# Order of the Vector engine's work within one turn of the combined prompt and paged stick-breaking attention loop

A Trainium2 kernel in raw Bass, reviewed for correctness before it was run.

## The reference

~~~python
import jax, jax.numpy as jnp
from jax import lax
import numpy as np
D_MODEL = 1024
BATCH = 1
SEQ = 512
DEPTH = 2
DEC_BATCH = 8
DEC_SEQ = 4
PAST_LEN = 2048
PAGE_SIZE = 128
N_META = 16
BLOCK = 128
META_PAD = BLOCK - N_META
CHUNK_A = 128
CHUNK_C = 64
H_A = 4
DK_A = 128
DV_A = 128
H_B = 8
DH_B = 64
H_C = 4
DK_C = 128
DV_C = 256
GATE_RANK = 16
GATE_TAU = 16.0
SB_BIAS_INIT = -6.5
D_FF = 4 * D_MODEL
N_EVEN = (DEPTH + 1) // 2
N_ODD = DEPTH // 2
MIX_EVEN = H_A * DV_A + H_B * DH_B
MIX_ODD = H_C * DV_C
EVEN_SPLITS = (H_A * DK_A, H_A * DK_A, H_A * DV_A, H_A * DV_A, H_A, H_A, H_B * DH_B, H_B * DH_B, H_B * DH_B)
ODD_SPLITS = (H_C * DK_C, H_C * DK_C, H_C * DV_C, H_C * DV_C, GATE_RANK)
EVEN_IN = sum(EVEN_SPLITS)
ODD_IN = sum(ODD_SPLITS)
EPS = 1e-6
kernel_name = "hybrid_mlstm_stickbreak_gla_decode_step"
f32 = jnp.float32
def _rms(x, g):
    xf = x.astype(f32)
    y = xf * lax.rsqrt(jnp.mean(xf * xf, axis=-1, keepdims=True) + EPS)
    return (y * g.astype(f32)).astype(x.dtype)
def _head_rms(h, g, n_heads):
    shp = h.shape
    hf = h.astype(f32).reshape(shp[:-1] + (n_heads, shp[-1] // n_heads))
    hf = hf * lax.rsqrt(jnp.mean(hf * hf, axis=-1, keepdims=True) + EPS)
    return hf.reshape(shp) * g.astype(f32)
def _split(x, sizes):
    out, off = [], 0
    for s in sizes:
        out.append(x[..., off:off + s])
        off += s
    return out
def _heads(t, h):
    return t.reshape(t.shape[:-1] + (h, t.shape[-1] // h))
def _to_chunks(x, c):
    B, L, H = x.shape[:3]
    rest = x.shape[3:]
    x = x.reshape((B, L // c, c, H) + rest)
    return x.transpose((1, 0, 3, 2) + tuple(range(4, x.ndim)))
def _from_chunks(y):
    nc, B, H, c, d = y.shape
    return y.transpose(1, 0, 3, 2, 4).reshape(B, nc * c, H, d)
def _mlstm_chunked(q, k, v, log_i, log_f, C0, n0, m0, chunk):
    xs = tuple(_to_chunks(a.astype(f32), chunk) for a in (q, k, v, log_i, log_f))
    causal = jnp.tril(jnp.ones((chunk, chunk), bool))
    def step(carry, inp):
        C, n, m = carry
        qc, kc, vc, ic, fc = inp
        b = jnp.cumsum(fc, axis=-1)
        d_log = jnp.where(causal, b[..., :, None] - b[..., None, :] + ic[..., None, :], -jnp.inf)
        inter = b + m[..., None]
        m_t = jnp.maximum(inter, jnp.max(d_log, axis=-1))
        s = jnp.einsum('bhtk,bhsk->bhts', qc, kc) * jnp.exp(d_log - m_t[..., None])
        w_inter = jnp.exp(inter - m_t)
        num = w_inter[..., None] * jnp.einsum('bhtk,bhkv->bhtv', qc, C) + jnp.einsum('bhts,bhsv->bhtv', s, vc)
        den = w_inter * jnp.einsum('bhtk,bhk->bht', qc, n) + jnp.sum(s, axis=-1)
        h = num / jnp.maximum(jnp.abs(den), jnp.exp(-m_t))[..., None]
        b_last = b[..., -1]
        g = b_last[..., None] - b + ic
        m_new = jnp.maximum(b_last + m, jnp.max(g, axis=-1))
        w_k = jnp.exp(g - m_new[..., None])
        w_d = jnp.exp(b_last + m - m_new)
        C_new = w_d[..., None, None] * C + jnp.einsum('bhs,bhsk,bhsv->bhkv', w_k, kc, vc)
        n_new = w_d[..., None] * n + jnp.einsum('bhs,bhsk->bhk', w_k, kc)
        return (C_new, n_new, m_new), h
    (C, n, m), hs = lax.scan(step, (C0.astype(f32), n0.astype(f32), m0.astype(f32)), xs)
    return _from_chunks(hs), C, n, m
def _gla_chunked(q, k, v, log_g, S0, chunk):
    xs = tuple(_to_chunks(a.astype(f32), chunk) for a in (q, k, v, log_g))
    causal = jnp.tril(jnp.ones((chunk, chunk), bool))
    def step(S, inp):
        qc, kc, vc, gc = inp
        b = jnp.cumsum(gc, axis=2)
        o_inter = jnp.einsum('bhtk,bhkv->bhtv', qc * jnp.exp(b), S)
        rel = jnp.where(causal[:, :, None], b[:, :, :, None, :] - b[:, :, None, :, :], -jnp.inf)
        a = jnp.einsum('bhtk,bhsk,bhtsk->bhts', qc, kc, jnp.exp(rel))
        o = o_inter + jnp.einsum('bhts,bhsv->bhtv', a, vc)
        b_last = b[:, :, -1]
        S_new = jnp.exp(b_last)[..., None] * S + jnp.einsum('bhsk,bhsv->bhkv', kc * jnp.exp(b_last[:, :, None, :] - b), vc)
        return S_new, o
    S, os_ = lax.scan(step, S0.astype(f32), xs)
    return _from_chunks(os_), S
def _stick_breaking(q, k, v, mask, bias):
    z = jnp.einsum('bthd,bshd->bhts', q.astype(f32), k.astype(f32)) * (DH_B ** -0.5) + bias.astype(f32)[None, :, None, None]
    log_stay = jnp.where(mask, jax.nn.log_sigmoid(-z), 0.0)
    after = lax.cumsum(log_stay, axis=3, reverse=True)
    after = jnp.concatenate([after[..., 1:], jnp.zeros_like(after[..., :1])], axis=-1)
    w = jnp.where(mask, jnp.exp(jax.nn.log_sigmoid(z) + after), 0.0)
    return jnp.einsum('bhts,bshd->bthd', w, v.astype(f32))
def _sb_prompt(q, k, v, valid, bias):
    B, L, H, d = q.shape
    nb = L // BLOCK
    qb = q.reshape(B, nb, BLOCK, H, d).transpose(1, 0, 2, 3, 4)
    pos = jnp.arange(L)
    def one(args):
        q_blk, blk = args
        t_pos = blk * BLOCK + jnp.arange(BLOCK)
        mask = (pos[None, :] < t_pos[:, None]) & valid[None, :]
        return _stick_breaking(q_blk, k, v, mask, bias)
    out = lax.map(one, (qb, jnp.arange(nb)))
    return out.transpose(1, 0, 2, 3, 4).reshape(B, L, H, d)
def _even_proj(xn, w_in, b_gate):
    q_a, k_a, v_a, o_a, i_a, f_a, q_b, k_b, v_b = _split(xn @ w_in, EVEN_SPLITS)
    log_i = i_a.astype(f32) + b_gate[:H_A].astype(f32)
    log_f = jax.nn.log_sigmoid(f_a.astype(f32) + b_gate[H_A:].astype(f32))
    return (_heads(q_a, H_A), _heads(k_a, H_A) * (DK_A ** -0.5), _heads(v_a, H_A), o_a, log_i, log_f,
            _heads(q_b, H_B), _heads(k_b, H_B), _heads(v_b, H_B))
def _even_out(h_a, o_a, h_b, g_head, w_out, dt):
    B, L = h_a.shape[:2]
    y_a = _head_rms(h_a.reshape(B, L, -1), g_head, H_A) * jax.nn.sigmoid(o_a.astype(f32))
    y = jnp.concatenate([y_a, h_b.reshape(B, L, -1)], axis=-1).astype(dt)
    return y @ w_out
def _odd_proj(xn, w_in, w_gate_up, b_gate_up):
    q, k, v, r, g_down = _split(xn @ w_in, ODD_SPLITS)
    log_g = jax.nn.log_sigmoid((g_down @ w_gate_up).astype(f32) + b_gate_up.astype(f32)) / GATE_TAU
    return _heads(q, H_C) * (DK_C ** -0.5), _heads(k, H_C), _heads(v, H_C), r, _heads(log_g, H_C)
def _odd_out(o, r, g_head, w_out, dt):
    B, L = o.shape[:2]
    y = _head_rms(o.reshape(B, L, -1), g_head, H_C) * jax.nn.silu(r.astype(f32))
    return y.astype(dt) @ w_out
def _mlp(x, w_up, w_down):
    h = jax.nn.relu(x @ w_up)
    return (h * h) @ w_down
def setup_inputs(seed: int = 0) -> dict:
    key = jax.random.key(seed)
    ks = jax.random.split(key, 24)
    n_pages = PAST_LEN // PAGE_SIZE
    n_pool = (DEC_BATCH * n_pages * 5) // 4
    nrm = jax.random.normal
    page_table = jax.random.permutation(ks[8], n_pool)[:DEC_BATCH * n_pages].reshape(DEC_BATCH, n_pages).astype(jnp.int32)
    b_gate_even = jnp.concatenate([0.1 * nrm(ks[12], (N_EVEN, H_A)), 3.0 + 0.1 * nrm(ks[13], (N_EVEN, H_A))], axis=-1)
    return {
        "x_prompt": nrm(ks[0], (BATCH, SEQ, D_MODEL), f32),
        "x_sample": nrm(ks[1], (DEC_BATCH, DEC_SEQ, D_MODEL), f32),
        "cache_sb_k": nrm(ks[2], (N_EVEN, n_pool, PAGE_SIZE, H_B, DH_B), f32),
        "cache_sb_v": nrm(ks[3], (N_EVEN, n_pool, PAGE_SIZE, H_B, DH_B), f32),
        "state_mlstm_c": nrm(ks[4], (N_EVEN, DEC_BATCH, H_A, DK_A, DV_A), f32),
        "state_mlstm_n": nrm(ks[5], (N_EVEN, DEC_BATCH, H_A, DK_A), f32),
        "state_mlstm_m": nrm(ks[6], (N_EVEN, DEC_BATCH, H_A), f32),
        "state_gla_s": 0.1 * nrm(ks[7], (N_ODD, DEC_BATCH, H_C, DK_C, DV_C), f32),
        "page_table": page_table,
        "meta_tokens": nrm(ks[9], (N_META, D_MODEL), f32),
        "norm_gains": 1.0 + 0.02 * nrm(ks[10], (DEPTH, 4, D_MODEL), f32),
        "w_in_even": nrm(ks[11], (N_EVEN, D_MODEL, EVEN_IN), f32) * D_MODEL ** -0.5,
        "b_gate_even": b_gate_even,
        "b_sb_even": SB_BIAS_INIT + 0.3 * nrm(ks[23], (N_EVEN, H_B), f32),
        "g_head_even": 1.0 + 0.02 * nrm(ks[14], (N_EVEN, H_A * DV_A), f32),
        "w_out_even": nrm(ks[15], (N_EVEN, MIX_EVEN, D_MODEL), f32) * MIX_EVEN ** -0.5,
        "w_in_odd": nrm(ks[16], (N_ODD, D_MODEL, ODD_IN), f32) * D_MODEL ** -0.5,
        "w_gate_up_odd": nrm(ks[17], (N_ODD, GATE_RANK, H_C * DK_C), f32) * GATE_RANK ** -0.5,
        "b_gate_up_odd": 0.1 * nrm(ks[18], (N_ODD, H_C * DK_C), f32),
        "g_head_odd": 1.0 + 0.02 * nrm(ks[19], (N_ODD, H_C * DV_C), f32),
        "w_out_odd": nrm(ks[20], (N_ODD, MIX_ODD, D_MODEL), f32) * MIX_ODD ** -0.5,
        "w_up": nrm(ks[21], (DEPTH, D_MODEL, D_FF), f32) * D_MODEL ** -0.5,
        "w_down": nrm(ks[22], (DEPTH, D_FF, D_MODEL), f32) * D_FF ** -0.5,
    }
def reference(x_prompt, x_sample, cache_sb_k, cache_sb_v, state_mlstm_c, state_mlstm_n, state_mlstm_m, state_gla_s,
              page_table, meta_tokens, norm_gains, w_in_even, b_gate_even, b_sb_even, g_head_even, w_out_even,
              w_in_odd, w_gate_up_odd, b_gate_up_odd, g_head_odd, w_out_odd, w_up, w_down):
    dt = x_prompt.dtype
    B = x_prompt.shape[0]
    DB, T = x_sample.shape[:2]
    pad = jnp.zeros((B, META_PAD, D_MODEL), dt)
    meta = jnp.broadcast_to(meta_tokens.astype(dt)[None], (B, N_META, D_MODEL))
    hp = jnp.concatenate([pad, meta, x_prompt], axis=1)
    Lp = hp.shape[1]
    valid = jnp.arange(Lp) >= META_PAD
    hs = x_sample
    p_k, p_v, p_c, p_n, p_m, p_s = [], [], [], [], [], []
    s_k, s_v, s_c, s_n, s_m, s_s = [], [], [], [], [], []
    for layer in range(DEPTH):
        g = norm_gains[layer]
        xpn = _rms(hp, g[0])
        xsn = _rms(hs, g[0])
        if layer % 2 == 0:
            e = layer // 2
            qa, ka, va, oa, li, lf, qb, kb, vb = _even_proj(xpn, w_in_even[e], b_gate_even[e])
            li = jnp.where(valid[None, :, None], li, -jnp.inf)
            lf = jnp.where(valid[None, :, None], lf, 0.0)
            ha, C, n, m = _mlstm_chunked(qa, ka, va, li, lf,
                                         jnp.zeros((B, H_A, DK_A, DV_A), f32), jnp.zeros((B, H_A, DK_A), f32),
                                         jnp.zeros((B, H_A), f32), CHUNK_A)
            hb = _sb_prompt(qb, kb, vb, valid, b_sb_even[e])
            mix_p = _even_out(ha, oa, hb, g_head_even[e], w_out_even[e], dt)
            p_k.append(kb[:, META_PAD:])
            p_v.append(vb[:, META_PAD:])
            p_c.append(C)
            p_n.append(n)
            p_m.append(m)
            qa, ka, va, oa, li, lf, qb, kb, vb = _even_proj(xsn, w_in_even[e], b_gate_even[e])
            ha, C, n, m = _mlstm_chunked(qa, ka, va, li, lf, state_mlstm_c[e], state_mlstm_n[e], state_mlstm_m[e], T)
            k_past = cache_sb_k[e][page_table].reshape(DB, -1, H_B, DH_B)
            v_past = cache_sb_v[e][page_table].reshape(DB, -1, H_B, DH_B)
            P = k_past.shape[1]
            k_all = jnp.concatenate([k_past, kb.astype(k_past.dtype)], axis=1)
            v_all = jnp.concatenate([v_past, vb.astype(v_past.dtype)], axis=1)
            mask = jnp.arange(P + T)[None, :] < (P + jnp.arange(T))[:, None]
            hb = _stick_breaking(qb, k_all, v_all, mask, b_sb_even[e])
            mix_s = _even_out(ha, oa, hb, g_head_even[e], w_out_even[e], dt)
            s_k.append(kb)
            s_v.append(vb)
            s_c.append(C)
            s_n.append(n)
            s_m.append(m)
        else:
            o_i = layer // 2
            q, k, v, r, lg = _odd_proj(xpn, w_in_odd[o_i], w_gate_up_odd[o_i], b_gate_up_odd[o_i])
            k = jnp.where(valid[None, :, None, None], k, 0.0)
            lg = jnp.where(valid[None, :, None, None], lg, 0.0)
            o, S = _gla_chunked(q, k, v, lg, jnp.zeros((B, H_C, DK_C, DV_C), f32), CHUNK_C)
            mix_p = _odd_out(o, r, g_head_odd[o_i], w_out_odd[o_i], dt)
            p_s.append(S)
            q, k, v, r, lg = _odd_proj(xsn, w_in_odd[o_i], w_gate_up_odd[o_i], b_gate_up_odd[o_i])
            o, S = _gla_chunked(q, k, v, lg, state_gla_s[o_i], T)
            mix_s = _odd_out(o, r, g_head_odd[o_i], w_out_odd[o_i], dt)
            s_s.append(S)
        hp = hp + _rms(mix_p.astype(dt), g[1])
        hs = hs + _rms(mix_s.astype(dt), g[1])
        hp = hp + _rms(_mlp(_rms(hp, g[2]), w_up[layer], w_down[layer]).astype(dt), g[3])
        hs = hs + _rms(_mlp(_rms(hs, g[2]), w_up[layer], w_down[layer]).astype(dt), g[3])
    y_prompt = hp[:, META_PAD + N_META:]
    return (y_prompt, hs,
            jnp.stack(p_k), jnp.stack(p_v), jnp.stack(p_c), jnp.stack(p_n), jnp.stack(p_m), jnp.stack(p_s),
            jnp.stack(s_k), jnp.stack(s_v), jnp.stack(s_c), jnp.stack(s_n), jnp.stack(s_m), jnp.stack(s_s))
_drawn_inputs = setup_inputs
def setup_inputs(seed=0):
    import zlib
    import numpy as np
    out = dict(_drawn_inputs(seed))
    spreads = {}
    factors = {}
    for name, (base, spread) in spreads.items():
        noise = np.random.default_rng([zlib.crc32(name.encode()), seed]).standard_normal(out[name].shape)
        drawn = base * np.exp(spread * noise) if base else spread * noise
        out[name] = __import__('jax').numpy.asarray(drawn.astype(out[name].dtype))
    for name, factor in factors.items():
        out[name] = (out[name] * factor).astype(out[name].dtype)
    return out
~~~

## The kernel before

This version passed the check below.

Parts that the change does not touch are left out, as marked.

~~~python
from contextlib import ExitStack
import numpy as np
import concourse.bass as bass
from concourse import mybir
D = 1024
P = 128
KB = D // P
SEQ, N_META, DEC_B, DEC_T = 512, 16, 8, 4
N_SAMP = DEC_B * DEC_T
N_TOK = SEQ + N_SAMP + N_META
HALF = N_TOK // 2
N_TILE = SEQ // P
SAMP0, META0 = SEQ, SEQ + N_SAMP
T4 = N_SAMP + N_META
H_A, H_B, H_C = 4, 8, 4
DH_B = 64
DV_C = 256
N_PAGES = 16
D_FF = 4 * D
EPS = 1e-6
N_EVEN_BLK = 28
QA, KA, VA, OA, QB, KBB, VB = range(0, 28, 4)
N_ODD_BLK = 24
QC, KC, VC, RC = 0, 4, 8, 16
SLAB_TILES = 16
SLAB = SLAB_TILES * P
MLP_GROUPS = D_FF // 512
S_EVEN, S_OUT, S_MLP, S_ODD = 14, 4, 4 * MLP_GROUPS, 12
SLAB0 = {"even": 0, "out0": 14, "mlp0": 18, "odd": 50, "out1": 62, "mlp1": 66}
N_SLABS = 98
NEG = -1e30
C_ID, C_ONE, C_U, C_NEG, C_NEG4, C_SBM, C_SEL, C_SEQM = 0, 128, 256, 384, 512, 560, 688, 1200
C_NEWM = 1208
C_HEAD, C_QRY = C_NEWM + 32, C_NEWM + 40
C_END = C_QRY + DEC_T
# ... lines 36 to 82 left out
def build(nc, x, weights, w_gate, w_gdn, w_gup, k_cache, v_cache, pages, c_in, gla_in, m_in, gains, g_even, g_odd,
# ... lines 84 to 86 left out
    ALU, ACT = mybir.AluOpType, mybir.ActivationFunctionType
    ctx = ExitStack()
    with ctx:
# ... lines 90 to 92 left out
        def sem(name):
            return ctx.enter_context(nc.semaphore(name))
        ROW = N_TOK * 4
# ... lines 96 to 137 left out
        ps = ctx.enter_context(nc.psum_tensor("ps", [P, 8, 512], f32))
        wg = at("wg", o_pj, [P, KB, 40])
        rows = at("rows", o_xn, [H_A, 8, N_TOK])
        R_B, R_M, R_RM, R_W, R_A, R_WK, R_T, R_RST = range(8)
# ... lines 142 to 166 left out
        PG = N_PAGES // 4
        GB = PG * 4 * P * 4
        ROWN = 4 * DEC_B
# ... lines 170 to 187 left out
        WZ = 1280
        WA = WZ + SEQ + N_META
# ... lines 190 to 207 left out
        KOFF = [0, 512, 896, 1152]
        own = None
        NAMES = """rout mout xld cld out hi lo used pj_done pj_act pj_dve gate gate_ev up_done dn_done
# ... lines 211 to 215 left out
        S = {n: sem(n) for n in NAMES}
        def expv(act, out, in_, **k):
            return act.activation(out, in_, ACT.Exp, **k)
        RAW = [sem("raw0"), sem("raw1")]
        CREDIT = 16
# ... lines 221 to 236 left out
        NS = {"even": S_EVEN, "out0": S_OUT, "odd": S_ODD, "out1": S_OUT}
        PJ0 = {"even": 0, "out0": S_EVEN, "odd": S_EVEN + S_OUT, "out1": S_EVEN + S_OUT + S_ODD}
        COLS = [slice(0, HALF), slice(HALF, N_TOK)]
# ... lines 240 to 314 left out
        def mlp_act(act, L):
            s0, d0, u0 = SLAB0[f"mlp{L}"], 128 * L + CREDIT, 64 * L
            def group(g, last=False):
# ... lines 318 to 332 left out
                split_hi(act, g * 2 + (s0 + 2) // 2, 1)
                if not last:
                    act.wait_ge(S["dn_done"], g * 16 + (d0 + 8))
                    split_hi(act, g * 2 + (s0 + 4) // 2, 0)
# ... lines 337 to 340 left out
        def mlp_dve(dve, L):
            s0, d0, u0 = SLAB0[f"mlp{L}"], 128 * L + CREDIT, 64 * L
            own.link(dve.memset(pj[:, 0:8, :], 0.0))
            def group(g, last=False):
# ... lines 345 to 355 left out
                for par in range(2):
                    if par == 1 and not last:
                        split_lo(dve, g * 2 + (s0 + 4) // 2, 0)
                    for h in range(2):
# ... lines 360 to 369 left out
        def norm_act(act, n, src, split=None, after=None, first=False):
            for h in range(2):
                m = 2 * n + h
                if after is not None:
                    act.wait_ge(S["n_h"], after + h + 1)
                act.activation(xn[:, :, COLS[h]], src[:, :, COLS[h]], ACT.Square).then_inc(S["n_sq"], 1)
# ... lines 376 to 378 left out
            for h in range(2):
# ... lines 380 to 384 left out
                act.activation(rstd[:, h], rstd[:, h], ACT.Exp, scale=-0.5).then_inc(S["n_rs"], 1)
            if split is not None:
                for h in range(2):
                    act.wait_ge(S["n_xn"], 2 * split + h + 1)
# ... lines 389 to 452 left out
        def rows_dve(dve):
            R = lambda k: rows[:, k, :]
# ... lines 455 to 507 left out
        W_, A_, WK_, EM_ = range(4)
# ... lines 509 to 527 left out
        def mlstm_dve(dve):
            def turn(i, last):
# ... lines 530 to 569 left out
                dve.tensor_tensor(hn[:, :, :], hx[:, :, 0:P],
                                  rec[:, :].rearrange("p (c o) -> p c o", o=1).to_broadcast([P, 5, P]), ALU.mult)\
                   .then_inc(S["m_hn"], 1)
                if not last:
                    head_dve(dve, i + 1)
                dve.wait_ge(S["m_rs"], i + 1)
# ... lines 576 to 633 left out
        def mlstm_pe(pe):
            q = qkv[:, 0, :]
            tile = lambda a, c: a[:, P * c:P * c + (P if c < 4 else T4)]
            def turn(i, last):
# ... lines 638 to 661 left out
                mm.then_inc(S["m_it"], 1)
                if not last:
                    start_pe(pe, i + 1)
                pe.wait_ge(S["m_y"], i + 1)
# ... lines 666 to 729 left out
        KLD = [sem(f"kld{g}") for g in range(4)]
        VLD = [sem(f"vld{g}") for g in range(4)]
        N_POOL = k_cache.shape[0]
# ... lines 733 to 799 left out
        def page_exp(act, i, u):
            act.wait_ge(S["b_t"], i * 2 + (u + 1))
            act.activation(lg[:, u % 2], lg[:, u % 2], ACT.Exp).then_inc(S["b_w"], 1)
        def page_z_dve(dve, i, u):
            dve.tensor_copy(sg[0:N_SAMP, :, 0:1].rearrange("p (b c) o -> p b (c o)", c=8),
                            spn[:, :].rearrange("p (b s c) -> p b s c", s=DEC_B, c=8)
                            [:, :, bass.ds(i * 2 + u, 1), :].rearrange("p b s c -> p b (s c)"))
            dve.wait_ge(S["b_l"], i * 2 + (u + 1))
            zt = ps[:, 6, :].rearrange("p (a c) -> p a c", c=ROWN)
            dve.scalar_tensor_tensor(zg[:, :, :], zt, 0.0, lg[:, u % 2], ALU.min, ALU.subtract)
            own.link(dve.scalar_tensor_tensor(sg[:, :, 1:].rearrange("p c a -> p a c"), zt, 0.0, lg[:, u % 2],
                                              ALU.max, ALU.add))
            f2 = lambda a: a[:, :, :].rearrange("p c a -> p (c a)")
            dve.tensor_tensor_scan(f2(ssg), f2(smk), f2(sg), 0.0, ALU.mult, ALU.add).then_inc(S["b_sp"], 1)
        def page_sub(dve, i, u):
            dve.wait_ge(S["b_A"], i * 2 + (u + 1))
            dve.tensor_tensor(lg[:, u % 2], zg[:, :, :], ps[:, 6, :].rearrange("p (c a) -> p a c", a=N_PAGES), ALU.subtract)\
               .then_inc(S["b_t"], 1)
        def own_heads_dve(dve, i, u):
            dve.wait_ge(S["v_used"], i * 8 + (4 * u + 8))
            dve.tensor_tensor(outm[:, :].rearrange("p (h d) -> p h d", d=DH_B), ps[:, 7, :]
                              .rearrange("p (h d) -> p h d", d=DH_B),
                              cst[:, C_HEAD:C_HEAD + H_B].rearrange("p (h o) -> p h o", o=1)
                              .to_broadcast([P, H_B, DH_B]), ALU.mult).then_inc(S["b_om"], 1)
        def page_out(dve, i, u):
            for r, c in ((0, 0), (64, 4)):
                ins = dve.tensor_tensor(pj[r:r + 64, QB:QB + 4, bass.ds(i * (2 * DEC_T) + (SAMP0 + DEC_T * u), DEC_T)],
                                        ps[r:r + 64, 7, 0:16].rearrange("p (b c) -> p b c", c=DEC_T),
                                        osn[r:r + 64, :].rearrange("p (b s c) -> p b s c", s=DEC_B, c=8)
                                        [:, :, bass.ds(i * 2 + u, 1), c:c + 4].rearrange("p b s c -> p b (s c)"), ALU.add)
            ins.then_inc(S["b_ev"], 1)
        WID = [SEQ - P * k for k in range(4)]
        ZB = [(0, 0), (1, 0), (2, 0), (2, 256)]
        META = slice(WZ, WZ + SEQ)
        METAQ = slice(WZ + SEQ, WA)
        def pair_dve(dve, i, u):
            blk = lambda b: pj[:, bass.ds(i + (b + u // 2), 1), :].rearrange("p a n -> p (a n)")
            dve.tensor_copy(bh[:, :], bsb[:, bass.ds(i * 2 + u, 2)])
            dve.tensor_copy(kP[:, :], blk(KBB))
            dve.tensor_copy(vF[:, :], blk(VB))
            for j in range(2):
                r = 64 * j
                ins = dve.tensor_copy(qz[r:r + 64, j, :],
                                      pj[r:r + 64, bass.ds(i + (QB + u // 2), 1), :].rearrange("p a n -> p (a n)"))
            ins.then_inc(S["a_in"], 1)
        def values_pe(pe, i, u):
            if u:
                pe.wait_ge(S["b_ev"], i * 2 + (u + 1))
            for c in range(4):
                pe.transpose(ps[:, 4, P * c:P * c + P], vF[:, P * c:P * c + P], ident)
            pe.transpose(ps[0:N_META, 7, 384:512], vF[:, META0:N_TOK], ident).then_inc(S["v_tr"], 1)
        def values_dve(dve, i, u):
            dve.wait_ge(S["v_tr"], i + (u // 2 + 1))
            dve.tensor_copy(vP[:, 0:4, :], ps[:, 4, :].rearrange("p (c n) -> p c n", n=P))
            dve.tensor_copy(vP[0:N_META, 4, :], ps[0:N_META, 7, 384:512]).then_inc(S["v_ev"], 1)
        def pz_pe(pe, i, u):
            j = u % 2
            if j == 0:
                pe.wait_ge(S["a_in"], i + (u // 2 + 1))
            if u:
                pe.wait_ge(S["a_t"], i * 2 + u)
            for k in range(4):
                b, c = ZB[k]
                pe.matmul(ps[:, b, c:c + WID[k]], kP[:, P * k:P * k + P], qz[:, j, P * k:SEQ], start=True, stop=True)
            pe.matmul(ps[0:N_META, 3, 0:SEQ], kP[:, META0:N_TOK], qz[:, j, 0:SEQ], start=True, stop=True)
            pe.matmul(ps[0:N_META, 1, 384:400], kP[:, META0:N_TOK], qz[:, j, META0:N_TOK], start=True, stop=True)\
              .then_inc(S["a_z"], 1)
        def pz_act(act, i, u):
            j = u % 2
            act.wait_ge(S["a_z"], i * 2 + (u + 1))
            c = DH_B ** -0.5
            for dst, src in ((z[:, 0:512], ps[:, 0, :]), (z[:, 512:896], ps[:, 1, 0:384]), (z[:, 896:WZ], ps[:, 2, 0:384])):
                ins = act.activation(dst, src, ACT.Identity, scale=c, bias=bh[:, j:j + 1])
            for dst, src in ((z[0:N_META, META], ps[0:N_META, 3, :]), (z[0:N_META, METAQ], ps[0:N_META, 1, 384:400])):
                ins = act.activation(dst, src, ACT.Identity, scale=c, bias=bh[0:N_META, j:j + 1])
            ins.then_inc(S["a_x2"], 1)
        def psoft_act(act, i, u):
            if u:
                act.wait_ge(S["a_v"], i * 2 + u)
            act.wait_ge(S["a_x2"], i * 10 + (5 * u + 1))
            softplus_act(act, z[:, 0:WZ], lz[:, 0:WZ], S["a_x2"], i * 10 + (5 * u + 1)).then_inc(S["a_l"], 1)
            softplus_act(act, z[0:N_META, WZ:WA], lz[0:N_META, WZ:WA], S["a_x2"], i * 10 + (5 * u + 3)).then_inc(S["a_l"], 1)
        FULL = [(slice(0, P), slice(0, WZ)), (slice(0, N_META), slice(WZ, WA))]
        def diag_mask(dve, buf, meta):
            for k in range(4):
                dve.tensor_tensor(buf[:, KOFF[k]:KOFF[k] + P], buf[:, KOFF[k]:KOFF[k] + P], strict, ALU.mult)
            return dve.tensor_tensor(meta, buf[0:N_META, METAQ], strict[0:N_META, 0:N_META], ALU.mult)
        def psp_dve(dve, i, j):
            for n, (r, c) in enumerate(FULL):
                dve.wait_ge(S["a_l"], i * 4 + (2 * j + n + 1))
                own.link(dve.scalar_tensor_tensor(sp[r, c], z[r, c], 0.0, lz[r, c], ALU.max, ALU.add))
                own.link(dve.scalar_tensor_tensor(z[r, c], z[r, c], 0.0, lz[r, c], ALU.min, ALU.subtract))
            diag_mask(dve, sp, sp[0:N_META, METAQ]).then_inc(S["a_sp"], 1)
        def suffixes_pe(pe, i, j):
            pe.wait_ge(S["a_sp"], i * 2 + (j + 1))
            for k in range(4):
                b, c = ZB[k]
                pe.matmul(ps[:, b, c:c + WID[k]], after, sp[:, KOFF[k]:KOFF[k] + WID[k]], start=True, stop=k == 3)
                for l in range(k + 1, 4):
                    o_ = P * (l - k)
                    pe.matmul(ps[:, b, c + o_:c + WID[k]], ones, sp[:, KOFF[l]:KOFF[l] + WID[l]], start=False, stop=l == 3)
            pe.matmul(ps[0:N_META, 3, 0:SEQ], after[0:N_META, 0:N_META], sp[0:N_META, META], start=True, stop=False)
            for l in range(4):
                pe.matmul(ps[0:N_META, 3, P * l:SEQ], ones[:, 0:N_META], sp[:, KOFF[l]:KOFF[l] + WID[l]],
                          start=False, stop=l == 3)
            pe.matmul(ps[0:N_META, 1, 384:400], after[0:N_META, 0:N_META], sp[0:N_META, METAQ], start=True, stop=True)\
              .then_inc(S["a_A"], 1)
        def psub_dve(dve, i, j):
            dve.wait_ge(S["a_A"], i * 2 + (j + 1))
            for dst, src in (((slice(0, P), slice(0, 512)), ps[:, 0, :]), ((slice(0, P), slice(512, 896)), ps[:, 1, 0:384]),
                             ((slice(0, P), slice(896, WZ)), ps[:, 2, 0:384]), ((slice(0, N_META), META), ps[0:N_META, 3, :]),
                             ((slice(0, N_META), METAQ), ps[0:N_META, 1, 384:400])):
                ins = dve.tensor_tensor(lz[dst], z[dst], src, ALU.subtract)
            ins.then_inc(S["a_t"], 1)
        def pexp_act(act, i, j):
            act.wait_ge(S["a_t"], i * 2 + (j + 1))
            for r, c in FULL:
                ins = act.activation(lz[r, c], lz[r, c], ACT.Exp)
            ins.then_inc(S["a_e"], 1)
        def pmask_dve(dve, i, j):
            dve.wait_ge(S["a_e"], i * 2 + (j + 1))
            diag_mask(dve, lz, mw[:, :]).then_inc(S["a_w"], 1)
        def pv_prompt_pe(pe, i, j):
            pe.wait_ge(S["a_w"], i * 2 + (j + 1))
            pe.wait_ge(S["a_o"], i * 2 + (j + 1))
            if j == 0:
                pe.wait_ge(S["v_ev"], i + 1)
            pe.matmul(ps[:, 4, :], vP[0:N_META, 4, :], lz[0:N_META, META], start=True, stop=False)
            for k in range(4):
                mm = pe.matmul(ps[:, 4, P * k:SEQ], vP[:, k, :], lz[:, KOFF[k]:KOFF[k] + WID[k]], start=False, stop=k == 3)
            mm.then_inc(S["a_v"], 1)
        def pout_dve(dve, i, j):
            dve.wait_ge(S["b_o"], i * 2 + (j + 1))
            r = slice(64 * j, 64 * j + 64)
            blk = pj[r, bass.ds(i + QB, 1), :].rearrange("p a n -> p (a n)")
            dve.tensor_scalar(blk[:, 0:SEQ], ps[r, 4, :], 1.0, None, ALU.mult)
            dve.tensor_scalar(blk[:, META0:N_TOK], ps[r, 7, 64:64 + N_META], 1.0, None, ALU.mult).then_inc(S["a_o"], 1)
        def turns(eng, step, own_steps=None):
            with eng.Fori(0, 3) as i:
                if own_steps:
                    own.start(i, own_steps)
                for u in range(2):
                    step(i, u, False)
                if own_steps:
                    own.end(3)
            for u in range(2):
                step(3, u, u == 1)
        def load_keys(sp_):
            for g in range(4):
                if g == 2:
                    sp_.wait_ge(S["mout"], 32)
                load_k(sp_, 0, 0, g)
            def step(i, u, last):
                for g in range(4 if not last else 0):
                    load_k(sp_, i, u + 1, g)
            turns(sp_, step)
        def load_values(pool):
            with pool.Fori(0, DEC_B // 2) as i:
                for u in range(2):
                    for g in range(4):
                        load_v(pool, i, u, g)
        def attn_pe(pe):
            def step(i, u, last):
                suffixes_pe(pe, i, u)
                suffix_pe(pe, i, u)
                if not last:
                    qk_pe(pe, i, u + 1)
                    pz_pe(pe, i, u + 1)
                pv_prompt_pe(pe, i, u)
                if not last:
                    tr_pe(pe, i, u + 1)
                pv_pe(pe, i, u)
                out_pe(pe, i, u)
                if u == 1 and not last:
                    values_pe(pe, i, u + 1)
            pz_pe(pe, 0, 0)
            values_pe(pe, 0, 0)
            qk_pe(pe, 0, 0)
            tr_pe(pe, 0, 0)
            turns(pe, step)
        def attn_act(act):
            def step(i, u, last):
                pexp_act(act, i, u)
                page_exp(act, i, u)
                if not last:
                    page_z_act(act, i, u + 1)
                    pz_act(act, i, u + 1)
                    psoft_act(act, i, u + 1)
                    page_act(act, i, u + 1)
            pz_act(act, 0, 0)
            psoft_act(act, 0, 0)
            act.wait_ge(S["mout"], 32)
            page_z_act(act, 0, 0)
            page_act(act, 0, 0)
            turns(act, step)
        def attn_dve(dve):
            def step(i, u, last):
                if not last:
                    qs_dve(dve, i, u + 1)
                if u == 1 and not last:
                    pair_dve(dve, i, u + 1)
                psub_dve(dve, i, u)
                page_sub(dve, i, u)
                pmask_dve(dve, i, u)
                own_heads_dve(dve, i, u)
                pout_dve(dve, i, u)
                page_out(dve, i, u)
                if u == 1 and not last:
                    values_dve(dve, i, u + 1)
                if not last:
                    psp_dve(dve, i, u + 1)
                    page_z_dve(dve, i, u + 1)
            dve.memset(qz[:, :, :], 0.0)
            own.link(dve.memset(qs[:, :, :], 0.0))
            qs_dve(dve, 0, 0)
            dve.wait_ge(S["rout"], 32)
            pair_dve(dve, 0, 0)
            dve.memset(sg[:, :, 0:1], 0.0)
            own.link(dve.memset(smk[:, :, :], 1.0))
            own.link(dve.memset(smk[:, :, 0:1], 0.0))
            values_dve(dve, 0, 0)
            psp_dve(dve, 0, 0)
            page_z_dve(dve, 0, 0)
            turns(dve, step, 10)
        LEVELS = [64, 32, 16, 8, 4, 2, 1, 0]
        X = [at("X0", o_M, [P, H_C, N_TOK]), at("X1", o_M + 4 * ROW, [P, H_C, N_TOK])]
        E = at("E", o_M + 8 * ROW, [P, H_C, N_TOK])
        cum = at("cum", o_M + 12 * ROW, [P, H_C, N_TOK])
        o = o_M + 16 * ROW
        AT = at("AT", o, [P, 5, H_C, P]); o += 5 * H_C * P * 4
        sfin = at("sfin", o, [P, H_C, DV_C])
        gmk = at("gmk", o, [P, 8, P], i32); o += 4096
        gm4 = at("gm4", o, [T4, 5, T4], i32); o += 960
        el = at("el", o, [P, H_C, 13]); o += 224
        assert o <= o_xn
        lgp = at("lgp", o_M + 16 * ROW, [P, H_C, N_TOK])
        lgn = at("lgn", o_M + 20 * ROW, [P, H_C, N_TOK])
        o = o_M + 8 * ROW
        ATh = at("ATh", o, [P, 5, P]); o += 2560
        KT = at("KT", o, [P, 5, P]); o += 2560
        VT = at("VT", o, [P, 5, DV_C]); o += 5120
        Ss = at("Ss", o, [P, 5, DV_C]); o += 5120
        gqm = at("gqm", o, [P, 416]); o += 1664
        elh = at("elh", o, [P, 13]); o += 64
        gos = at("gos", o, [P, 2]); o += 32
        gsq = at("gsq", o, [P, 5]); o += 32
        grs = at("grs", o, [P, 5]); o += 32
        assert o <= o_M + 16 * ROW
        o = o_pj
        gq = at("gq", o, [P, N_TOK]); o += ROW
        gk = at("gk", o, [P, N_TOK]); o += ROW
        gv = at("gv", o, [P, 2, N_TOK]); o += 2 * ROW
        sr = at("sr", o, [P, 2, N_TOK]); o += 2 * ROW
        gkm = at("gkm", o, [N_SAMP, DEC_B, P]); o += 4096
        assert o <= o_pj + 8 * ROW
        on = at("on", o_pj + 24 * ROW, [P, 5, DV_C])
        rst = at("rst", o_pj + 24 * ROW, [P, N_TOK])
        wgd = at("wgd", o_pj + 27 * ROW, [P, KB, 16])
        wgu = at("wgu", o_s + 1184, [16, H_C * P])
        gd = at("gd", o_s + 1184 + 2048, [16, N_TOK])
        s0b = at("s0b", o_xn, [P, 2, DEC_B, DV_C])
        TAU = 16.0
        flat = lambda a: a.rearrange("p h t -> p (h t)")
        UNITS = [(l, c) for l in range(8) for c in range(5) if c < 4 or LEVELS[l] <= 8]
        def gdown_pe(pe):
            pe.wait_ge(S["n_xn"], 6)
            pe.wait_ge(S["wgl"], 32)
            for h in range(2):
                for k in range(KB):
                    mm = pe.matmul(ps[0:16, 4 + h, 0:HALF], wgd[:, k, :], xn[:, k, COLS[h]], start=k == 0, stop=k == KB - 1)
            mm.then_inc(S["gd_ps"], 1)
            pe.wait_ge(S["gd_ok"], 2)
        def gdown_act(act):
            act.wait_ge(S["gd_ps"], 1)
            for h in range(2):
                act.activation(gd[:, COLS[h]], ps[0:16, 4 + h, 0:HALF], ACT.Copy).then_inc(S["gd_ok"], 1)
        def lgate_pe(pe):
            for h in range(H_C):
                pe.matmul(ps[:, 3, T4 * h:T4 * h + T4], wgu[:, P * h:P * h + P], gd[:, SEQ:N_TOK], start=True, stop=True)
            for h in range(H_C):
                mm = pe.matmul(ps[:, 4 + h, :], wgu[:, P * h:P * h + P], gd[:, 0:SEQ], start=True, stop=True)
            mm.then_inc(S["g_lg"], 1)
            pe.wait_ge(S["g_nb"], 1)
        def lgate_act(act):
            act.wait_ge(S["g_lg"], 1)
            for h in range(H_C):
                ins = act.activation(lgn[:, h, SEQ:N_TOK], ps[:, 3, T4 * h:T4 * h + T4], ACT.Identity, scale=-1.0,
                                     bias=bgu[:, h:h + 1])
            ins.then_inc(S["g_nb"], 1)
            for h in range(H_C):
                ins = act.activation(lgn[:, h, 0:SEQ], ps[:, 4 + h, :], ACT.Identity, scale=-1.0, bias=bgu[:, h:h + 1])
            ins.then_inc(S["g_a"], 1)
        def softgate_act(act):
            act.wait_ge(S["g_a"], 1)
            softplus_act(act, flat(lgn[:, :, :]), flat(lgp[:, :, :]), S["g_a"], 1).then_inc(S["g_l"], 1)
        def softgate_dve(dve):
            dve.wait_ge(S["g_l"], 1)
            dve.scalar_tensor_tensor(flat(lgp[:, :, :]), flat(lgn[:, :, :]), 0.0, flat(lgp[:, :, :]), ALU.max, ALU.add)\
               .then_inc(S["g_sp"], 1)
        def gla_pre_act(act):
            for l, w in enumerate(LEVELS[:-1]):
                act.wait_ge(S["g_ex"], l + 1)
                e = E[:, :, 0:SEQ] if w > 8 else E[:, :, :]
                act.activation(e, e, ACT.Exp, scale=1.0 / TAU).then_inc(S["g_E"], 1)
            act.wait_ge(S["g_x"], 7)
            act.activation(E[:, :, :], cum[:, :, :], ACT.Exp, scale=-1.0 / TAU).then_inc(S["g_E"], 1)
            act.wait_ge(S["g_ex"], 8)
            act.activation(E[:, :, :], E[:, :, :], ACT.Exp, scale=1.0 / TAU).then_inc(S["g_E"], 1)
            for a, b, c in ((0, 4, cum[:, :, P - 1:SEQ:P]), (4, 12, cum[:, :, SAMP0 + DEC_T - 1:META0:DEC_T]),
                            (12, 13, cum[:, :, N_TOK - 1:N_TOK])):
                act.activation(el[:, :, a:b], c, ACT.Exp, scale=-1.0 / TAU).then_inc(S["g_el"], 1)
        def level_exp_dve(dve, l):
            w = LEVELS[l]
            if w > 8:
                v = lambda a: a[:, :, 0:SEQ].rearrange("p h (b c) -> p h b c", c=2 * w)
                lo, hi, ref = (slice(0, w), slice(w, 2 * w), slice(w - 1, w))
                sl = lambda a, r: v(a)[:, :, :, r]
                shape = [P, H_C, SEQ // (2 * w), w]
            else:
                v = lambda a: flat(a).rearrange("p (b c) -> p b c", c=2 * w)
                lo, hi, ref = (slice(0, w), slice(w, 2 * w), slice(w - 1, w))
                sl = lambda a, r: v(a)[:, :, r]
                shape = [P, H_C * N_TOK // (2 * w), w]
            if l:
                dve.wait_ge(S["g_x"], l)
            r = sl(cum[:, :, :], ref).to_broadcast(shape)
            dve.tensor_tensor(sl(E[:, :, :], lo), sl(cum[:, :, :], lo), r, ALU.subtract)
            dve.tensor_tensor(sl(E[:, :, :], hi), r, sl(cum[:, :, :], hi), ALU.subtract).then_inc(S["g_ex"], 1)
            def scale():
                x = X[l % 2]
                q, k = pj[:, QC:QC + 4, :], pj[:, KC:KC + 4, :]
                dve.wait_ge(S["g_E"], l + 1)
                if l >= 2:
                    dve.wait_ge(S["g_p"], UNITS.index((l - 1, 0)))
                dve.tensor_tensor(sl(x[:, :, :], lo), sl(k, lo), sl(E[:, :, :], lo), ALU.mult)
                dve.tensor_tensor(sl(x[:, :, :], hi), sl(q, hi), sl(E[:, :, :], hi), ALU.mult).then_inc(S["g_x"], 1)
            return scale
        def level_pick(dve, l):
            if l:
                dve.wait_ge(S["g_c"], UNITS.index((l, 0)))
            for c in range(5):
                if (l, c) not in UNITS:
                    continue
                u = UNITS.index((l, c))
                dve.wait_ge(S["g_p"], u + 1)
                if c < 4:
                    dve.copy_predicated(AT[:, c, :, :], gmk[:, l:l + 1, :].to_broadcast([P, H_C, P]),
                                        ps[:, u % 8, :].rearrange("p (h n) -> p h n", n=P)).then_inc(S["g_c"], 1)
                else:
                    dve.copy_predicated(AT[0:T4, 4, :, 0:T4], gm4[:, l - 3:l - 2, :].to_broadcast([T4, H_C, T4]),
                                        ps[0:T4, u % 8, 0:H_C * T4].rearrange("p (h n) -> p h n", n=T4)).then_inc(S["g_c"], 1)
        def levels_pe(pe):
            for u, (l, c) in enumerate(UNITS):
                if c == 0 and l < 7:
                    pe.wait_ge(S["g_x"], l + 1)
                if u >= 8:
                    pe.wait_ge(S["g_c"], u - 7)
                cols = slice(P * c, P * c + (P if c < 4 else T4))
                n = P if c < 4 else T4
                for h in range(H_C):
                    k, q = (X[l % 2][:, h, cols],) * 2 if l < 7 else (pj[:, KC + h, cols], pj[:, QC + h, cols])
                    mm = pe.matmul(ps[0:n, u % 8, h * n:h * n + n], k, q, start=True, stop=True)
                mm.then_inc(S["g_p"], 1)
        def gla_pre_dve(dve):
            pj_all(dve, "odd")
            dve.wait_ge(S["grst"], 48)
            dve.wait_ge(S["g_sp"], 1)
            for h in range(H_C):
                own.link(dve.tensor_tensor_scan(cum[:, h, :], rst[:, :], lgp[:, h, :], 0.0, ALU.mult, ALU.add))
            own.link(dve.memset(AT[:, :, :, :], 0.0))
            dve.tensor_scalar(pj[:, QC:QC + 4, :], pj[:, QC:QC + 4, :], float(P) ** -0.5, None, ALU.mult)
            for l in range(7):
                scale = level_exp_dve(dve, l)
                if l:
                    level_pick(dve, l - 1)
                scale()
            level_pick(dve, 6)
            dve.wait_ge(S["g_E"], 8)
            level_pick(dve, 7)
            own.link(dve.tensor_tensor(X[0][:, :, :], pj[:, QC:QC + 4, :], E[:, :, :], ALU.mult))
            ch = lambda a: a[:, :, 0:SEQ].rearrange("p h (c t) -> p h c t", t=P)
            sm = lambda a: a[:, :, SAMP0:META0].rearrange("p h (s t) -> p h s t", t=DEC_T)
            dve.tensor_tensor(ch(E), ch(cum), ch(cum)[:, :, :, P - 1:P].to_broadcast([P, H_C, 4, P]), ALU.subtract)
            dve.tensor_tensor(sm(E), sm(cum), sm(cum)[:, :, :, DEC_T - 1:DEC_T].to_broadcast([P, H_C, DEC_B, DEC_T]), ALU.subtract)
            dve.tensor_tensor(E[:, :, META0:N_TOK], cum[:, :, META0:N_TOK],
                              cum[:, :, N_TOK - 1:N_TOK].to_broadcast([P, H_C, N_META]), ALU.subtract).then_inc(S["g_ex"], 1)
            dve.wait_ge(S["g_E"], 9)
            own.link(dve.tensor_tensor(X[1][:, :, :], pj[:, KC:KC + 4, :], E[:, :, :], ALU.mult))
            dve.wait_ge(S["g_el"], 3)
            own.link(dve.memset(gqm[:, :], 0.0))
            own.link(dve.memset(gsq[:, :], 1.0))
            dve.memset(on[:, :, :], 0.0)
        def gla_turns(eng, step, own_steps=None):
            with eng.Fori(0, H_C // 2 - 1) as i:
                if own_steps:
                    own.start(i, own_steps)
                for u in range(2):
                    step(i, u, False)
                if own_steps:
                    own.end(H_C // 2 - 1)
            for u in range(2):
                step(H_C // 2 - 1, u, u == 1)
        one_ = lambda a: a.rearrange("p a n -> p (a n)")
        def gla_head_dve(dve, i, u):
            hd = bass.ds(i * 2 + u, 1)
            dve.tensor_scalar(gq[:, :], one_(X[0][:, hd, :]), 1.0, None, ALU.mult)
            dve.tensor_copy(gk[:, :], one_(X[1][:, hd, :]))
            dve.tensor_copy(ATh[:, :, :], AT[:, :, hd, :].rearrange("p c h n -> p c (h n)"))
            dve.tensor_copy(gv[:, :, :], pj[:, bass.ds(i * 4 + (VC + 2 * u), 2), :])
            own.link(dve.tensor_copy(elh[:, :], one_(el[:, hd, :])))
            dve.tensor_copy(gqm[:, :].rearrange("p (s c) -> p s c", c=52)[:, :, 0:4],
                            gq[:, SAMP0:META0].rearrange("p (s t) -> p s t", t=DEC_T)).then_inc(S["h_cp"], 1)
# ... lines 1212 to 1221 left out
        def gla_dve(dve):
            def step(i, u, last):
# ... lines 1224 to 1243 left out
                dve.tensor_scalar(on[0:T4, 4, :], ps[0:T4, 1, 0:DV_C], grs[0:T4, 4:5], None, ALU.mult)\
                   .then_inc(S["h_y"], 1)
                if not last:
                    gla_head_dve(dve, i, u + 1)
                dve.tensor_copy(gos[:, :], god[:, bass.ds(i * 4 + 2 * u, 2)])
# ... lines 1249 to 1258 left out
                dve.wait_ge(S["h_mix"], n + 1)
                if not last:
                    gla_evac_dve(dve, i, u + 1)
            gla_head_dve(dve, 0, 0)
            gla_evac_dve(dve, 0, 0)
            gla_turns(dve, step, 20)
        SKV = [(6, 256), (7, 0), (7, 256), (0, 0), (0, 256), (2, 0), (2, 256), (3, 0)]
# ... lines 1266 to 1299 left out
        def gla_pe(pe):
            tile = lambda a, c: a[:, P * c:P * c + P]
            def step(i, u, last):
# ... lines 1303 to 1329 left out
                mm.then_inc(S["h_yt"], 1)
                if not last:
                    gla_start_pe(pe, i, u + 1)
            gla_start_pe(pe, 0, 0)
            gla_turns(pe, step)
        SLD = [sem("sld0"), sem("sld1")]
        N_CONST, N_OUT = 12, 4
# ... lines 1337 to 1501 left out
_INS = ["x", "weights", "w_gate", "w_gdn", "w_gup", "k_cache", "v_cache", "pages", "c_in", "gla_in", "m_in", "gains",
        "g_even", "g_odd", "b_gate", "b_gup", "b_sb", "b_sbrow", "b_sbcol",
        "const", "reset", "masks", "masks4"]
_OUTS = [(P, KB, N_TOK), (P, 8, N_TOK), (P, H_A, P + 1), (P, H_A, DEC_B, P + 1), (H_A, 1), (H_A, DEC_B),
         (H_C, P, DV_C), (H_C, P, DEC_B, DV_C)]
def lay_out(i):
# ... lines 1508 to 1527 left out
    return {
# ... lines 1529 to 1546 left out
        "b_sbcol": np_(np.tile(np.repeat(i["b_sb_even"][0], DEC_T), 4)[:, None]),
# ... lines 1548 to 1552 left out
def kernel(**inputs):
# ... lines 1554 to 1558 left out
    for name in _INS:
        arrays[f"in_{name}_dram"] = laid[name]
        args.append(nc.dram_tensor(f"in_{name}_dram", laid[name].shape, mybir.dt.from_np(laid[name].dtype),
                                   kind="ExternalInput").ap())
    for i, shape in enumerate(_OUTS):
        args.append(nc.dram_tensor(f"out_{i}_dram", shape, mybir.dt.float32, kind="ExternalOutput").ap())
# ... lines 1565 to 1577 left out
~~~

## The change

The change runs the next turn's softplus combination (`psp_dve`) and paged-score preparation (`page_z_dve`) straight after the current turn's masking, ahead of the three steps that drain the current turn's outputs. The suffix-sum inputs `sp` and `ssg` are then ready sooner, so TensorE can begin the next suffix sums while VectorE is still evacuating banks 4 and 7. No instruction, buffer or semaphore count changes, only the order on VectorE.

~~~diff
--- before.py
+++ after.py
@@ -1000,16 +1000,16 @@
                     pair_dve(dve, i, u + 1)
                 psub_dve(dve, i, u)
                 page_sub(dve, i, u)
                 pmask_dve(dve, i, u)
+                if not last:
+                    psp_dve(dve, i, u + 1)
+                    page_z_dve(dve, i, u + 1)
                 own_heads_dve(dve, i, u)
                 pout_dve(dve, i, u)
                 page_out(dve, i, u)
                 if u == 1 and not last:
                     values_dve(dve, i, u + 1)
-                if not last:
-                    psp_dve(dve, i, u + 1)
-                    page_z_dve(dve, i, u + 1)
             dve.memset(qz[:, :, :], 0.0)
             own.link(dve.memset(qs[:, :, :], 0.0))
             qs_dve(dve, 0, 0)
             dve.wait_ge(S["rout"], 32)
~~~

## The check

The check is the build for the chip, then a run in the instruction-level simulator with its race detector on. The run must end, and the outputs must be finite and agree with the reference within bounds. The ways it can end:

A. it passes
B. a data race: two accesses to the same memory (SBUF, PSUM or DRAM) that nothing orders, a PSUM bank conflict among them
C. a semaphore race: a wait that different increments can meet, or an increment or clear that is not ordered with a wait and can change what the wait sees
D. deadlock or hang: instructions wait on each other for ever, whether the build finds the cycle, the simulator stops, or the run times out
E. NaN or inf turns up in an output or on the way
F. wrong values: finite, but they differ from the reference by more than the check allows
G. a read of memory that was never written or still holds another tile's data, or an access out of bounds
H. the build refuses the kernel: no space, an operand or instruction that the hardware rules do not allow, or a check of the builder such as low-precision accumulation
I. the chip stops the program with an error

## The review, before the run

Let n = 2i+u. VectorE's turn is now: `qs_dve(n+1)`, `pair_dve`, `psub`, `page_sub`, `pmask` (all n), then `psp(n+1)`, `page_z(n+1)`, then `own_heads`, `pout`, `page_out` (n), then `values_dve(n+1)`.

**Deadlock.** VectorE now blocks on `a_l` and `b_l` of n+1 before it signals `b_om`, `a_o` and `b_ev` of n.
- `a_l(n+1)` comes from `psoft_act`, which waits on `a_v >= n+1`. That is `pv_prompt_pe(n)`, which needs `a_w(n)` (signalled just before by `pmask_dve`) and `a_o >= n+1`.
- `a_o >= n+1` cannot mean `pout(n)`, because `pout(n)` waits on `b_o(n)`, which must follow `pv_prompt_pe(n)`. It means one earlier credit plus `pout(n-1)`, already past.
- `b_l(n+1)` comes from `page_act(n+1)`. The TensorE work that feeds it, `qk_pe(n+1)` and `tr_pe(n+1)`, stands before `pv_pe(n)`. `own_heads_dve(n)` waits for `pv_pe(n)` through `v_used`, so those steps cannot have depended on `own_heads(n)` in the version that passed.
- `out_pe(n)` may wait longer for `b_om`, but nothing that `psp` or `page_z` needs follows it on TensorE.
- `page_act`'s own waits are left out. A wait there on `b_ev(n)` would close a cycle, but its destination `lg` is double-buffered, so it has no need of one.

**Lost implied ordering.** Formerly `a_sp(n+1)` and `b_sp(n+1)` implied that `page_out(n)` and `values_dve(n+1)` were done. They no longer do, so TensorE may enter `suffixes_pe(n+1)` while VectorE reads banks 4 and 7.
- `suffixes_pe` writes banks 0–3, and the suffix result that `page_sub` reads is in bank 6. These are disjoint from 4 and 7, so the skill's PSUM rule on guarding by bank is kept.
- Bank 4 is next written by `pv_prompt_pe(n+1)`, behind `a_o` and `a_w(n+1)`. `pmask(n+1)` follows `page_out(n)` in VectorE order.
- Bank 7 is next written by `pv_pe(n+1)`, after that same wait. `values_pe` waits explicitly on `b_ev`.
- `pz_pe(n+2)` waits on `a_t(n+1)`. `qk_pe(n+2)` needs the queries from `qs_dve(n+2)`. Both come after `page_out(n)`.
- `vP` from `values_dve(n+1)` is guarded by `v_ev` on even turns.

**Buffers written earlier.**
- `sp`: its last reader, `suffixes_pe(n)`, is closed by the `a_A` wait in `psub_dve(n)`.
- `z` and `lz`: `pz_act(n+1)` runs after `a_z`, which is after `a_t(n)`. `psoft_act(n+1)` overwrites `lz` only after `a_v`. The meta weights were copied to `mw`.
- `zg`: its reader `page_sub(n)` signals `b_t`, `page_exp(n)` waits on that, and `page_act(n+1)` follows it on ScalarE. The `b_l` wait covers it.
- `sg` and `ssg`: `suffix_pe(n)` has finished when `page_sub(n)` passes `b_A`.
- Bank 6: `page_z_dve(n+1)` reads it after `b_l`. TensorE next writes it after `b_sp(n+1)`.
- `lg`: `pv_pe(n)` reads slot n%2, while turn n+1 uses the other slot.

**Counts.** `psp_dve` makes four `own.link` calls and `page_z_dve` one. Two steps give the 10 in `turns(dve, step, 10)`, in the same relative order. `a_sp` and `b_sp` still rise once per turn, and waits still use i*2+(u+1). The last step skips the pair as before.

**Same-engine hazards.** `diag_mask` reads `sp` after its links. The scan reads `sg` after its link. `own_heads`, `pout` and `page_out` touch `outm`, `pj` and `osn`, none of which the moved code names.

**Numerics.** The operands and arithmetic are identical, and no buffer gains an unwritten read.

**Least trust.** The address layout is not shown. If `outm` or `mw` shared bytes with `zg`, `sg`, `ssg` or `sp`, the old order would have kept the lifetimes apart and the new one would not. They have distinct names and nothing visible suggests overlap; the visible aliasing is between phases. Such a fault would show as a race or as a read of memory that still holds another tile's data.

Chances: A 86%, B 4%, C 1%, D 4%, E 0.5%, F 3%, G 0.5%, H 0.5%, I 0.5%.

Forecast: A

## The result

The version failed with a data race.

~~~text
RaceCondition: Single-core race (core 0)
READ(pj_58) without proper synchronization with prior op WRITE(pj_58) which is DVE instruction #350, but this READ is only synchronized with DVE instructions through #347.
Prior Instruction I-7058 : DVE TensorTensor out=[dt.float32@pj_58_set:R[DVE_tmp_7069][[15680, 64], [560, 4], [1, 4]]] in=[dt.float32@ps_set+3584:[[4096, 64], [1, 16]], dt.float32@osn_116_set:R[DVE_tmp_7063][[256, 64], [64, 4], [1, 4]]] op=AluOpType.add 
Current Instruction I-7114 : DVE TensorCopy out=[dt.float32@qz_121_set:[[1120, 64], [1, 560]]] in=[dt.float32@pj_58_set:R[DVE_tmp_7121][[15680, 64], [1, 560]]] 
~~~

## The repair

A later version passed the same check. Against the failing version:

~~~diff
--- before.py
+++ after.py
@@ -991,18 +991,19 @@
             act.wait_ge(S["mout"], 32)
             page_z_act(act, 0, 0)
             page_act(act, 0, 0)
             turns(act, step)
         def attn_dve(dve):
             def step(i, u, last):
                 if not last:
                     qs_dve(dve, i, u + 1)
                 if u == 1 and not last:
+                    dve.wait_ge(S["b_ev"], i * 2 + (u + 1))
                     pair_dve(dve, i, u + 1)
                 psub_dve(dve, i, u)
                 page_sub(dve, i, u)
                 pmask_dve(dve, i, u)
                 if not last:
                     psp_dve(dve, i, u + 1)
                     page_z_dve(dve, i, u + 1)
                 own_heads_dve(dve, i, u)
                 pout_dve(dve, i, u)
~~~

## Why

**The two instructions.** The prior write is `page_out`. It reads `ps` at offset 3584 = 7*512, which is bank 7, and writes 64 partitions, four blocks 560 apart, four columns each. That is `pj[r:r+64, QB:QB+4, ...]` with r = 0. The current read is `pair_dve`: a copy of 560 contiguous elements of `pj` into the first half of a `qz` row, on 64 partitions, so j = 0.

**Why they overlap.** `page_out(i, u)` writes the four sample columns of sequence 2i+u into all four blocks QB to QB+3. `pair_dve(i, 2)`, called in step (i, 1), copies block QB+i+1 at its full width, sample columns 512 to 543 included. So it reads columns that `page_out(i, 0)` has just written. The only `pair_dve` in the loop is in the u = 1 step, and I-7058 precedes I-7114, which fits u = 0 and u = 1 of one trip. The message does not say which trip.

**What ordered them before.** In the old order `page_out(i, 0)` was followed by `psp_dve(i, 1)` and `page_z_dve(i, 1)`, which make five `own.link` calls. Only then came `pair_dve(i, 2)` in the next step. The body of `own.link` is left out, but the result fits a link that makes VectorE wait for its own marked instruction, and so for everything before it. The change puts all five links ahead of `page_out`. Between `page_out(i, 0)` and `pair_dve(i, 2)` only `qs_dve` remains. `values_dve` is skipped when u = 0.

**The numbers.** Suppose data instructions are numbered in code order. With #350 as the first half of `page_out`, #349 and #348 are the two of `pout_dve`, and #347 is `own_heads_dve`. `pout_dve` waits on `b_o`. If `out_pe` (left out) waits on `b_om`, VectorE has a completion chain up to #347 and no later, as the tool says.

**Why only this pair of steps.** `page_out(i, 1)` is followed by `values_dve(i, 2)`, whose `v_tr` wait depends on `values_pe`, which waits on `b_ev`. That orders it for later trips. `pout_dve` writes block QB+i, a different block from the one `pair_dve` reads.

**The repair.** Its one line is `dve.wait_ge(S["b_ev"], i * 2 + (u + 1))`, placed before `pair_dve`. At u = 1 it asks for 2i+2. By then 2i+1 `page_out` calls have been issued, so the wait can only be met, and only covers `page_out(i, 0)`, if `b_ev` starts with one credit. `values_pe` asks for 2i+3 after 2i+2 calls, which agrees. The increment sits on the second half of `page_out`, and the passing run shows that the race detector takes this to cover the first half too. It is a true order between write and read, so it cures the race, and the reordering itself is kept.

**Not settled.** The credit on `b_ev`, the body of `own.link`, and `qs_dve` are not visible. Narrowing the `qz` copy to the columns `pz_pe` uses might also remove the conflict; not run.

## On a chip

Probably only the checker objects to this pair. The Trainium skill's page "VectorE: DVE Perf Modes" says a same-engine read after write can be stale without a semaphore, but also that one intervening VectorE op removed it in the cases measured there, and here several copies stand between. Moreover the racing columns lie in 512 to 543, while `pz_pe` reads `qz` only in `0:SEQ` and `META0:N_TOK`; a use of `qz` in lines left out would change the second point.

## The review in hindsight

The review had the right heading, "Lost implied ordering", but applied it only to TensorE. It asked what `a_sp` and `b_sp` no longer imply and did not ask what the five moved `own.link` calls no longer imply for VectorE itself.

The step that fell short is under same-engine hazards: "`own_heads`, `pout` and `page_out` touch `outm`, `pj` and `osn`, none of which the moved code names." That is true, but it compares only the moved code with the steps it jumped over. The needed comparison was between those steps and what now follows them, which is `qs_dve` and `pair_dve` of the next step.

The printed lines were enough to raise the alarm. `page_out` writes `QB:QB+4`. `pair_dve` reads `bass.ds(i + (QB + u // 2), 1)` at full width. When u = 0 no `own.link` and no `values_dve` lies between them. The review counted the links for `turns(dve, step, 10)` and found the total unchanged, but did not check what their new position still covered. It gave B 4% and placed its least trust in hidden address overlap.

## What to carry to other kernels

When code that carries same-engine waits is moved, list what those waits used to cover behind them, and look for every later read or write of those bytes on the same engine, across the step and trip boundary. Program order on VectorE alone does not order a later VectorE read after a write: the race detector rejected it here, and the Trainium skill says a same-engine read after write can be stale. Compare whole access patterns: a full-width copy can touch columns that its consumer never uses and still conflict with a write. An unchanged count of waits says nothing about whether they still stand in the right place.
